# A change to a kernel

A Trainium2 kernel in Tile. Each change is traced through the code before it is run; then its result is given, and at the end why.

## The inputs

From the reference program:

~~~python
D_MODEL = 1024
BATCH = 1
SEQ = 1024
DEPTH = 2
N_MIXERS = 2
N_A_LAYERS = (DEPTH + 1) // 2
N_B_LAYERS = DEPTH // 2
RMS_EPS = 1e-6
LRU_WIDTH = D_MODEL
LRU_HEADS = 4
LRU_BLOCK = LRU_WIDTH // LRU_HEADS
CONV_WIDTH = 4
LRU_C = 8.0
RWKV_HEAD = 64
RWKV_HEADS = D_MODEL // RWKV_HEAD
DECAY_LORA = 64
AAA_LORA = 64
GATE_LORA = 128
RWKV_GN_EPS = 64e-5
MEM_LEN = 256
MEM_HEADS = 4
MEM_HEAD_DIM = D_MODEL // MEM_HEADS
D_FF = 4 * D_MODEL
kernel_name = "hybrid_rglru_rwkv7_memxattn"
~~~

The reference program's inputs, by name, type and shape:

~~~text
x: float32 [1, 1024, 1024]
mem: float32 [1, 256, 1024]
ln_gains: float32 [2, 6, 1024]
mem_norm: float32 [1024]
a_conv_w: float32 [1, 4, 1024]
a_conv_b: float32 [1, 1024]
a_w_in: float32 [1, 1024, 2048]
a_b_in: float32 [1, 2048]
a_gate_w: float32 [1, 2, 4, 256, 256]
a_gate_b: float32 [1, 2, 4, 256]
a_lambda: float32 [1, 1024]
a_w_out: float32 [1, 1024, 1024]
a_b_out: float32 [1, 1024]
b_mu: float32 [1, 6, 1024]
b_w_rkv: float32 [1, 3, 1024, 1024]
b_w0: float32 [1, 1024]
b_w1: float32 [1, 1024, 64]
b_w2: float32 [1, 64, 1024]
b_a0: float32 [1, 1024]
b_a1: float32 [1, 1024, 64]
b_a2: float32 [1, 64, 1024]
b_g1: float32 [1, 1024, 128]
b_g2: float32 [1, 128, 1024]
b_k_k: float32 [1, 1024]
b_k_a: float32 [1, 1024]
b_r_k: float32 [1, 16, 64]
b_gn_g: float32 [1, 1024]
b_gn_b: float32 [1, 1024]
b_w_o: float32 [1, 1024, 1024]
c_w_q: float32 [2, 1024, 1024]
c_w_kv: float32 [2, 1024, 2048]
c_w_o: float32 [2, 1024, 1024]
m_w_up: float32 [2, 1024, 4096]
m_w_down: float32 [2, 4096, 1024]
~~~

## The kernel

This version passes the check below. Parts that the changes do not touch are left out, as marked.

~~~python
from contextlib import ExitStack, contextmanager
import concourse.bass as bass
import concourse.tile as tile
from concourse import mybir
from concourse.masks import make_identity
F32 = mybir.dt.float32
F32R = mybir.dt.float32r
AF = mybir.ActivationFunctionType
ALU = mybir.AluOpType
AX = mybir.AxisListType
PSUM = bass.MemoryType.PSUM
DRAM = bass.MemoryType.DRAM
BUFS = {"u": 45}
LATE = 12
FETCH = (0, 2)
HALVES = 6
START = (1, 2, 2)
UP = (2, 2)
DOWN = (2, 2)
DSUMS = {"t1": ((0, 0), (0, 1), (0, 0)), "t2": ((0, 0), (1, 1), (0, 0)),
         "t3": ((0, 1), (1, 1), (0, 1)), "t4": ((1, 0), (1, 0), (0, 0))}
ROOM = {"w": 2}
MAKE = (4, 5)
D = 1024
KT = 8
EPS = 1e-6
class Nothing:
    def __getattr__(self, name):
        return self
    def __getitem__(self, key):
        return self
    def __call__(self, *a, **k):
        return self
    def __iter__(self):
        return iter([self, self])
class Net:
    def __init__(self, ctx, tc, I, plan=None):
# ... lines 38 to 45 left out
        self.I = I
# ... lines 47 to 52 left out
        self.cpool = ctx.enter_context(tc.tile_pool(name="cp", bufs=1))
        self.up = ctx.enter_context(tc.tile_pool(name="up", bufs=1))
        self.zp = ctx.enter_context(tc.tile_pool(name="zp", bufs=1))
        self.sp = ctx.enter_context(tc.tile_pool(name="sp", bufs=24))
        self.stack_a = self.stack_b = None
        self.psum_layout("pairs")
        self.dp = ctx.enter_context(tc.tile_pool(name="dp", bufs=1, space=DRAM))
# ... lines 60 to 70 left out
    def pin(self, ins):
        return self.tc.keep_in_program_order(ins)
    @contextmanager
    def behind(self):
        with ExitStack() as stack:
            if not self.rec:
                last = {i.engine: i for i in self.nc.cur_bb.bb.instructions}
                for i in last.values():
                    stack.enter_context(self.tc.issue_after(i))
            yield
    @contextmanager
    def line(self, name):
        with ExitStack() as stack:
            if not self.rec:
                last = self.lines.setdefault(name, {})
                for i in last.values():
                    stack.enter_context(self.tc.issue_after(i))
                given = self.nc.cur_bb.bb.instructions
                n = len(given)
            yield
            if not self.rec:
                for i in given[n:]:
                    last[i.engine] = i
    def nm(self, s):
        self.n += 1
        return f"{s}{self.n}"
    def const(self, shape, name):
        return self.cpool.tile(shape, F32, name=name, tag=name)
    def unit(self, dt=F32, tag="u"):
        return self.up.tile([128, 1024], dt, name=self.nm(tag), tag=tag, bufs=BUFS[tag])
    def half_big(self, shape, dt=F32):
        return self.zp.tile([128] + shape, dt, name=self.nm("z"), tag="z", bufs=2)
    def big(self, shape=(8, 512)):
        return [self.half_big(list(shape)) for _ in range(2)]
    def small(self, n=4):
        return self.sp.tile([128, 4], F32, name=self.nm("s"), tag="s")[:, :n]
    def psum_layout(self, kind):
# ... lines 108 to 110 left out
        def pool(stack, bufs):
            return stack.enter_context(self.tc.tile_pool(name=self.nm("pm"), bufs=bufs, space=PSUM))
# ... lines 113 to 121 left out
    def psum(self):
        return self.pp.tile([128, 1024], F32, name=self.nm("p"), tag="p")
    def bank(self, n=0):
        if self.rec:
            return Nothing()
        return self.pqs[n % len(self.pqs)].tile([128, 512], F32, name=self.nm("q"), tag="q")
    def dram(self, shape, dt=F32):
        n = self.nm("d")
        return self.dp.tile(shape, dt, name=n, tag=n)
    def cols(self):
        nc, I = self.nc, self.I
# ... lines 133 to 136 left out
        def add(name, ap, n):
            nonlocal pos
            rows.append((ap.rearrange("a (k p) -> (a k) p", p=128), pos, n * 8))
            self.coli[name] = pos
            pos += n * 8
# ... lines 142 to 157 left out
    def cols_fill(self, queue, upto):
        nc = self.nc
        t = self.unit()
        start = self.col_rows[0][1]
        o = 0
        while self.col_rows and self.col_rows[0][1] + self.col_rows[0][2] <= upto:
            ap, pos, n = self.col_rows.pop(0)
            queue.dma_start(t[o:o + n, 0:128], ap)
            o += n
        p = self.part()
        nc.tensor.transpose(p[:, :o], t[:o, 0:128], self.ident[:o, :o])
        nc.vector.tensor_copy(self.colt[:, start:start + o], p[:, :o])
    def col(self, name, k):
        i = self.coli[name] + k
        return self.colt[:, i:i + 1]
    def colv(self, name, n=8):
        i = self.coli[name]
        return self.colt[:, i:i + n]
    def bcast(self, row):
        t = self.unit()
        self.nc.sync.dma_start(t, row.partition_broadcast(128))
        return t
    def split(self, src, h=None, l=None, view=None, eng=None):
        h = self.unit(F32R) if h is None else h
        l = self.unit(F32R) if l is None else l
        hv, lv = (h, l) if view is None else (view(h), view(l))
        self.nc.scalar.copy(hv, src)
        (eng or self.nc.vector).tensor_tensor(lv, src, hv, ALU.subtract)
        return h, l
# ... lines 187 to 209 left out
    def take(self, desc):
        if self.rec:
            self.plan.append(desc)
            return Nothing(), Nothing()
        i = self.taken
        assert self.plan[i][0] == desc[0], (self.plan[i], desc)
        self.taken += 1
        self.fetch(i)
        return self.parts.pop(i)
    def fetch(self, i):
        if self.rec:
            return
        while self.within(i, self.loaded, self.depth + self.ahead):
            self.raws[self.loaded] = self.load(self.plan[self.loaded])
            self.loaded += 1
            self.advance(i)
        self.advance(i)
    def within(self, i, j, room):
        return j < len(self.plan) and sum(ROOM.get(e[0], 1) for e in self.plan[i + 1:j + 1]) <= room
    def advance(self, i):
        while self.split_done < self.loaded and self.within(i, self.split_done, self.depth):
            j = self.split_done
            raw = self.raws.pop(j)
            kind = self.plan[j][0]
            if kind == "w":
                self.parts[j] = raw, self.split(raw[0])
            else:
                self.parts[j] = self.split(raw)
            self.split_done += 1
    def part(self):
        return self.bank() if self.pqs else self.psum()[:, 0:512]
    def halves(self):
        if self.pqs:
            return [self.bank(n) for n in range(2)]
        p = self.psum()
        return [p[:, 0:512], p[:, 512:1024]]
    def wf(self, w, f):
        return self.take(("f", w[:, f * 128:f * 128 + 128]))
    def wk(self, rows):
        return self.take(("k", rows if isinstance(rows, list) else [rows]))
    def mm3(self, o, a, b, first, last, **kw):
        ah, al = a
        bh, bl = b
        mm = self.nc.tensor.matmul
        mm(o, ah, bh, start=first, stop=False, **kw)
        mm(o, ah, bl, start=False, stop=False, **kw)
        mm(o, al, bh, start=False, stop=last, **kw)
    def rstd(self, src, junk, n=D, eps=EPS, ss=None):
        nc = self.nc
        if ss is None:
            ss = self.small(1)
            nc.scalar.activation(junk, src, AF.Square, accum_out=ss)
        v = self.small(1)
        nc.gpsimd.tensor_scalar(v, ss, 1.0 / n, eps, ALU.mult, ALU.add)
        r = self.small(1)
        nc.gpsimd.tensor_tensor(r, v, self.nhalf[:, :1], ALU.pow)
        return r
    def prenorm_tile(self, x):
        o = self.unit()
        r = self.rstd(x, o)
        self.nc.vector.tensor_scalar(o, x, r, None, ALU.mult)
        return o
    def half(self, n=512, tiles=None):
        m = 1024 // n
        c = KT // m
        tiles = [self.unit(F32R) for _ in range(2 * c)] if tiles is None else tiles
        h, l = tiles[:c], tiles[c:]
        at = lambda t, k: t[k // m][:, (k % m) * n:(k % m) * n + n]
        return [(at(h, k), at(l, k)) for k in range(KT)]
# ... lines 279 to 319 left out
        def parts(name, ts, big=False):
            if big:
                z = self.half_big([4, 1024], F32R)
                st = [z[:, i, :] for i in range(4)]
            else:
                st = [self.unit(F32R) for _ in range(4)]
            for i, t in enumerate(ts):
                self.split(t, st[i], st[2 + i])
            at = lambda o, k: st[o + k // 2][:, (k % 2) * 512:(k % 2) * 512 + 512]
            B[name] = [(at(0, k), at(2, k)) for k in range(4)]
# ... lines 330 to 337 left out
        def sums(name, to, x, y):
            if name == "t2":
                to.extend(self.unit() for _ in range(2))
            for o, m, n in zip(to, x, y):
                nc.vector.tensor_tensor(o, m, n, ALU.subtract)
            parts(name, to)
# ... lines 344 to 374 left out
    def make(self, w, i):
        if i >= len(MAKE):
            self.depth, self.ahead = 2, 0
            self.fetch(self.taken - 1)
            return
        self.depth, self.ahead = 0, 2
        two, first = self.take(("w", w, i))
        self.made[i] = two, first, self.combine_w(two, first)
    def product(self, o, a, b, first, last):
        h, l = a
        for k in range(4):
            ks = slice(k * 128, k * 128 + 128)
            self.mm3(o, (h[:, ks], l[:, ks]), b[k], first and k == 0, last and k == 3, skip_group_check=True)
    def cphase(self, w, n, B, func, evac, then=None, ahead=2):
# ... lines 389 to 407 left out
        def finish(i):
            x, c0, c1, two, first = st[i]
            st[i] = x, [], c0, c1, self.made.pop(i)[2] if i in self.made else self.combine_w(two, first)
        def p6(x, y, c0, c1, A, at):
            self.product(x, A["s2"], B["t2"], False, False)
            nc.scalar.copy(c0[:, b], x)
        def p5(x, y, c0, c1, A, at):
            y.append(self.bank(1 if at < ahead else place(at)))
            self.product(y[0], A["s1"], B["t1"], True, False)
            nc.scalar.copy(c1[:, b], y[0])
        def p7(x, y, c0, c1, A, at):
            self.product(x, A["s3"], B["t3"], False, False)
            nc.vector.tensor_add(c1[:, b], c1[:, b], x)
        def p3(x, y, c0, c1, A, at):
            self.product(y[0], A["s4"], B["b22"], False, True)
            nc.vector.tensor_add(c0[:, b], c0[:, b], y[0])
        def p4(x, y, c0, c1, A, at):
            self.product(x, A["a22"], B["t4"], False, True)
            nc.scalar.activation(c1[:, a], x, func or AF.Copy)
        def end(i):
            c0, c1 = st.pop(i)[2:4]
            if func is not None:
                nc.scalar.activation(c0, c0, func)
                nc.scalar.activation(c1[:, b], c1[:, b], func)
            behind.append(evac(i, c0, c1))
        behind = []
        def rest():
            while behind:
                behind.pop(0)()
        def narrow(i):
            if i >= n - 2:
                self.depth, self.ahead = 2 * (n - 1 - i), 0
        def together(two, mid=lambda: None, late=lambda: None, third=None):
# ... lines 441 to 461 left out
        def second_half():
            self.psum_layout("banks")
            self.catch_up()
# ... lines 465 to 495 left out
    def tile_of(self, z):
        return lambda tt: z[tt // 4][:, :, (tt % 4) * 128:(tt % 4) * 128 + 128]
    def tphase(self, rows, z, post, mid=None):
        zs = {}
        def zsplit(tt):
            if tt < 8:
                zs[tt] = self.split(z(tt), view=lambda t: t.rearrange("p (k t) -> p k t", t=128))
# ... lines 503 to 518 left out
    def catch_up(self):
        while self.later:
            self.later.pop(0)()
# ... lines 522 to 527 left out
        def turn(xs, hf):
            if combine:
                return self.combine_in(xs, hf, nextg, xt)
            xt.append(self.transpose_in(xs, nextg, None if raw is None else (lambda k: raw[hf][:, k, :]),
                                        copies=range(0, KT, 1 + hf)))
        todo, held = {}, {}
        def fetch(tt):
            if tt < 8 and tt not in held:
                held[tt] = self.unit()
                nc.sync.dma_start(held[tt], xsrc[tt * 128:tt * 128 + 128, :])
# ... lines 538 to 558 left out
                def third():
                    nc.vector.tensor_scalar(o, x, rn, None, ALU.mult)
                    st["xs"].append(o)
                    if tt % 4 == 3:
                        self.later.append(lambda xs=st["xs"]: turn(xs, tt // 4))
                        st["xs"] = []
                todo[tt, 2] = third
            todo[tt, 1] = second
        def post(tt, src, ss=None):
            self.catch_up()
            first(tt, src, ss)
            for t, n in ((tt - 1, 1), (tt - 2, 2)) + (((tt, 1), (tt - 1, 2), (tt, 2)) if tt == 7 or mlp and tt == 3 else ()):
                if (t, n) in todo:
                    todo.pop((t, n))()
        return post, xt
    def head(self, x, g, raw=None, beside=(0, 0)):
        xt = []
        ts = [self.unit() for _ in range(8)]
        for i, t in enumerate(ts):
            self.nc.sync.dma_start(t, x[i * 128:i * 128 + 128, :])
        for hf in range(2):
            xs = [self.prenorm_tile(t) for t in ts[hf * 4:hf * 4 + 4]]
            self.memkv(0, beside[hf])
            xt.append(self.transpose_in(xs, g, None if raw is None else (lambda k: raw[hf][:, k, :])))
        return xt
    def lncol(self, layer, i):
        return self.coli["ln"] + (layer * 6 + i) * 8
# ... lines 586 to 601 left out
        nc, I = self.nc, self.I
# ... lines 603 to 607 left out
        def u_head(hd):
            def evac(f, p):
                k = f - 8
                u = self.unit()
                nc.scalar.activation(u, p, AF.Identity, bias=self.col("b_in", f))
                c = self.unit()
                cw = lambda tap: self.col("conv_w", tap * 8 + k)
                nc.vector.tensor_scalar(c, u, cw(3), self.col("conv_b", k), ALU.mult, ALU.add)
                for s in (1, 2, 3):
                    nc.vector.scalar_tensor_tensor(c[:, s:], u[:, :1024 - s], cw(3 - s), c[:, s:], ALU.mult, ALU.add)
                conv[k] = (c, *self.split(c))
            self.fphase(w_in, [8 + 2 * hd, 9 + 2 * hd], xt, evac)
# ... lines 620 to 652 left out
        def y_tiles(fs):
            def evac(f, p):
                y = self.unit()
                nc.scalar.activation(y, p, AF.Gelu_apprx_tanh, bias=self.col("b_in", f))
                ys[f] = y
            self.fphase(w_in, fs, xt, evac)
        def mix(f):
            y, h = ys.pop(f), hs.pop(f)
            for hf in range(2):
                s = slice(hf * 512, hf * 512 + 512)
                nc.vector.tensor_mul(z[hf][:, f, :], y[:, s], h[:, s])
# ... lines 664 to 672 left out
        def post_b(tt, p):
            t = self.unit()
            nc.vector.tensor_add(t, p, bb)
            post(tt, t)
# ... lines 677 to 679 left out
    def memory(self):
        nc, I = self.nc, self.I
        ts = self.mem
        self.mtd = self.dram([4, 128, 1024])
        self.kvd = [self.dram([8, 128, 512]) for _ in range(2)]
        self.kv_done = [0, 0]
        self.kv_store = None
        tiles = [self.unit(F32R) for _ in range(4)]
        self.mt = self.half(256, tiles)
        self.transpose_in([self.prenorm_tile(t) for t in ts], self.coli["mem_norm"], dst=self.mt)
        self.mt_tiles = tiles
    def memory_out(self):
        for i, t in enumerate(self.mt_tiles):
            self.pin(self.nc.sync.dma_start(self.mtd[i], t.bitcast(F32)))
    def memory_again(self):
        tiles = [self.unit(F32R) for _ in range(4)]
        for i, t in enumerate(tiles):
            self.nc.gpsimd.dma_start(t, self.mtd[i])
        self.mt = self.half(256, tiles)
# ... lines 699 to 724 left out
    def kv_flush(self):
        if self.kv_store is not None:
            d, t = self.kv_store
            self.pin(self.nc.sync.dma_start(d, t[:, 0:512]))
            self.kv_store = None
# ... lines 730 to 744 left out
    def xattn(self, layer, xt, post, mid):
        nc, I = self.nc, self.I
        q, kv = {}, []
        def evac(i, c0, c1):
            def rest():
                for j, c in enumerate((c0, c1)):
                    q[2 * i + j] = self.split(c)
                if i == 2:
                    kv.extend(self.kv_load(layer))
                    kv[0][0] = self.split(kv[0][0])
            return rest
# ... lines 756 to 796 left out
        def flip(e):
            h, l = self.unit(F32R), self.unit(F32R)
            for mt, p in enumerate(self.halves()):
                s = slice(mt * 512, mt * 512 + 512)
                for i in range(4):
                    nc.tensor.transpose(p[:, i * 128:i * 128 + 128],
                                        e[:, i * 256 + mt * 128:i * 256 + mt * 128 + 128], self.ident)
                self.split(p, h[:, s], l[:, s])
            return h, l
        def values(hd, hf, pt):
            ph, pl = pt
            for j, p in enumerate(self.halves()):
                c = slice(hd * 256 + j * 128, hd * 256 + j * 128 + 128)
                for mt in range(2):
                    s = slice(mt * 512, mt * 512 + 512)
                    vh, vl = vt[mt]
                    self.mm3(p, (vh[:, c], vl[:, c]), (ph[:, s], pl[:, s]), mt == 0, mt == 1)
                nc.scalar.copy(z[hf][:, 2 * hd + j, :], p)
        steps = [(hd, hf) for hd in range(4) for hf in range(2)]
# ... lines 816 to 831 left out
    def mlp(self, layer, xt, raw, post, late=None):
        nc, I = self.nc, self.I
# ... lines 834 to 842 left out
            def sums():
                r11, r21 = [half(c0)[:, e] for e in range(2)]
                r12, r22 = [half(c1)[:, e] for e in range(2)]
                st = [self.unit() for _ in range(2)]
                s1, s2, s3, s4 = [half(t)[:, e] for t in st for e in range(2)]
                tt = nc.gpsimd.tensor_tensor
                tt(s1, r21, r22, ALU.add)
                tt(s2, s1, r11, ALU.subtract)
                nc.gpsimd.dma_start(to[:, 3:5], half(st[0]))
                tt(s3, r11, r21, ALU.subtract)
                tt(s4, r12, s2, ALU.subtract)
                nc.gpsimd.dma_start(to[:, 5:7], half(st[1]))
            return sums
        self.depth, self.ahead = UP
        left, right = slice(0, 512), slice(512, 1024)
        steps = (("p1", 0, "b11", "x", True, False, ((0, left, True),)),
                 ("p2", 1, "b21", "z", True, True, ((0, left, False),)),
                 ("p5", 3, "t1", "y", True, False, ((1, right, True),)),
                 ("p6", 4, "t2", "x", False, False, ((0, right, True),)),
                 ("p3", 6, "b22", "y", False, True, ((0, right, False),)),
                 ("p7", 5, "t3", "x", False, False, ((1, right, False),)),
                 ("p4", 2, "t4", "x", False, True, ((1, left, True),)))
        seq = [(g, *s) for g in range(4) for s in steps]
        rows, blocks, ops = {}, {}, {}
        def weights(g):
            v = down[g * 1024:g * 1024 + 1024, :].rearrange("(j e p) (n c) -> e n p j c", e=2, p=128, n=2)
            f = rows[g] = {}
            for e, n in ((0, 0), (1, 0), (0, 1), (1, 1)):
                f[e, n] = [self.unit() for _ in range(2)]
                for i, t in enumerate(f[e, n]):
                    nc.sync.dma_start(t.rearrange("p (j c) -> p j c", j=2), v[e, n, :, 2 * i:2 * i + 2, :])
        def block(m):
            if m < len(seq):
                g, _, qa = seq[m][:3]
                blocks[m] = [self.unit() for _ in range(2)]
                for i, t in enumerate(blocks[m]):
                    nc.sync.dma_start(t.rearrange("p (j c) -> p j c", j=2), spill[g][:, qa, 2 * i:2 * i + 2, :])
        def sums(m):
            if m >= len(seq) or seq[m][3] not in DSUMS:
                return []
            f = rows[seq[m][0]]
            o, x, y = DSUMS[seq[m][3]]
            return [lambda i=i: nc.vector.tensor_sub(f[o][i], f[x][i], f[y][i]) for i in range(2)]
        def parts(m):
            if m >= len(seq):
                return []
            ab = ops[m] = [], []
            name = seq[m][3]
            fs = rows[seq[m][0]][DSUMS[name][0] if name in DSUMS else {"b11": (0, 0), "b21": (1, 0), "b22": (1, 1)}[name]]
            return [lambda o=o, t=t: o.append(self.split(t)) for o, ts in zip(ab, (blocks.pop(m), fs)) for t in ts]
        def loads():
            block(0)
            weights(0)
            block(1)
        def first():
            for work in parts(0):
                work()
# ... lines 900 to 904 left out
        for m, (g, name, qa, qb, bank, begins, ends, to) in enumerate(seq):
# ... lines 906 to 913 left out
            A, B = ops.pop(m)
            work = [w for i in soon(m, 24) for w in parts(i)] + [w for i in soon(m, 23) for w in sums(i + 1)]
            line = lambda: self.line("down")
            for p in range(4):
# ... lines 918 to 921 left out
                if begins:
                    ps[bank, p] = self.bank(p + 1)
                o = ps[bank, p]
                for j in range(4):
                    at = slice((j % 2) * 512 + p * 128, (j % 2) * 512 + p * 128 + 128)
                    bt = slice((j % 2) * 512, (j % 2) * 512 + 512)
                    self.mm3(o, [t[:, at] for t in A[j // 2]], [t[:, bt] for t in B[j // 2]],
                             begins and j == 0, ends and j == 3, skip_group_check=True)
                with line():
                    for e, s, new in to:
# ... lines 932 to 956 left out
                        late.pop(0)
TURNS = [[f] for f in range(6)] + [[6, 7]]
SL, SO, ST = (2, 5, 8, 9), (2, 5, 8, 9), (6, 9, 12, 13)
ML, ME, MS = range(9, 17), range(10, 18), range(11, 19)
SE = [lambda nc: nc.gpsimd] * 3 + [lambda nc: nc.vector]
MQ = lambda nc, f: nc.sync if f < 4 else nc.gpsimd
DA = (2, 1)
LD = 3
POST = lambda nc: nc.vector
LC = 0.5 * 0.6065306597126334
def rwkv_consts(self):
    nc = self.nc
    c = self.const
    self.omu = c([128, 48], "omu")
    nc.vector.tensor_scalar(self.omu, self.colv("mu", 48), -1.0, 1.0, ALU.mult, ALU.add)
    self.w0h = c([128, 8], "w0h")
    nc.vector.tensor_scalar(self.w0h, self.colv("w0"), 0.5, None, ALU.mult)
    self.a0h = c([128, 8], "a0h")
    nc.vector.tensor_scalar(self.a0h, self.colv("a0"), 0.5, None, ALU.mult)
    self.kah = c([128, 8], "kah")
    nc.vector.tensor_scalar(self.kah, self.colv("k_a"), 0.5, None, ALU.mult)
    self.kam = c([128, 8], "kam")
    nc.vector.tensor_scalar(self.kam, self.colv("k_a"), -1.0, 1.0, ALU.mult, ALU.add)
    self.nkk = c([128, 8], "nkk")
    nc.vector.tensor_scalar(self.nkk, self.colv("k_k"), -1.0, None, ALU.mult)
    self.ind = c([128, 2], "ind")
    nc.gpsimd.memset(self.ind, 0.0)
    nc.gpsimd.memset(self.ind[0:64, 0:1], 1.0)
    nc.gpsimd.memset(self.ind[64:128, 1:2], 1.0)
    self.id64 = c([128, 64], "id64")
    nc.vector.tensor_add(self.id64, self.ident[:, 0:64], self.ident[:, 64:128])
    self.mask = c([128, 128], "mask")
    nc.gpsimd.memset(self.mask, 1.0)
    for h in range(2):
        r = slice(h * 64, h * 64 + 64)
        for i in range(2):
            m = self.mask[r, i * 64:i * 64 + 64]
            nc.gpsimd.affine_select(m, m, pattern=[[1, 64]], base=i - 1,
                                    channel_multiplier=-1, compare_op=ALU.is_ge, fill=0.0)
    self.db = c([128, 256], "db")
    self.pc = c([128, 128], "pc")
    self.ones = c([128, 128], "ones")
    nc.gpsimd.memset(self.ones, 0.0)
    for h in range(2):
        nc.gpsimd.memset(self.ones[h * 64:h * 64 + 64, h * 64:h * 64 + 64], 1.0)
    self.ones_r = self.cpool.tile([128, 128], F32R, name="ones_r", tag="ones_r")
    nc.vector.tensor_copy(self.ones_r, self.ones)
    self.center = c([128, 128], "center")
    nc.vector.scalar_tensor_tensor(self.center, self.ones, -1.0 / 64, self.ident, ALU.mult, ALU.add)
def rwkv_make_mix(self, X, i, hf, out, js=range(KT // 2)):
    nc = self.nc
    def parts(m):
        h, l = self.split(m)
        out.extend((h[:, s], l[:, s]) for s in (slice(0, 512), slice(512, 1024)))
    ms = []
    for j in js:
        m = self.unit()
        for k in (2 * j, 2 * j + 1):
            o = (k % 2) * 512
            mu = self.col("mu", i * 8 + k)
            nc.scalar.activation(m[:, o:o + 512], X[hf][:, k, :], AF.Copy, scale=self.omu[:, i * 8 + k:i * 8 + k + 1])
            if hf:
                nc.scalar.activation(m[:, o:o + 1], X[0][:, k, 511:512], AF.Identity, scale=mu, bias=m[:, o:o + 1])
            nc.vector.scalar_tensor_tensor(m[:, o + 1:o + 512], X[hf][:, k, :511], mu, m[:, o + 1:o + 512], ALU.mult, ALU.add)
        ms.append(m)
        if len(ms) > 1:
            parts(ms.pop(0))
    parts(ms.pop(0))
def rwkv_lora_weights(self, parts, out):
    nc = self.nc
    raw = self.unit()
    rv = raw.rearrange("p (k c) -> p k c", c=128)
    now, prev = self.unit(), self.unit()
    o = 0
    for w, mu, n in parts:
        nc.sync.dma_start(rv[:, :, o:o + n], w.rearrange("(k p) c -> p k c", p=128))
        o += n
    yield
    o = 0
    for w, mu, n in parts:
        cs = slice(o, o + n)
        i = self.coli["mu"] + mu * 8
        for dst, m in ((now, self.omu[:, mu * 8:mu * 8 + 8]), (prev, self.colt[:, i:i + 8])):
            nc.vector.tensor_tensor(dst.rearrange("p (k c) -> p k c", c=128)[:, :, cs], rv[:, :, cs],
                                    m.unsqueeze(2).broadcast_to([128, 8, n]), ALU.mult)
        o += n
        yield
# ... lines 1044 to 1046 left out
def rwkv_early(self, out):
    I = self.I
    rwkv_consts(self)
    yield
    for parts in ([(I["b_w1"][0], 1, 64), (I["b_a1"][0], 4, 64)], [(I["b_g1"][0], 5, 128)]):
        out.append([])
        yield from rwkv_lora_weights(self, parts, out[-1])
def rwkv(self, X, xt, lw_wa, lw_g, post, mid):
    nc, I = self.nc, self.I
    mm = nc.tensor.matmul
    hgd = self.dram([128, 1024])
    Vd = self.dram([1024, 2, 512])
# ... lines 1059 to 1061 left out
    MVd, STd = (self.dram([128, 8, 2, 1024]) for _ in range(2))
    Mod = self.dram([8, 2, 32, 16, 32])
    Ld = self.dram([4, 2, 2, 2, 16, 32, 32])
    Xd = self.dram([4, 2, 2, 2, 16, 32, 32])
    Xnd = self.dram([8, 2, 16, 32, 32])
# ... lines 1067 to 1073 left out
    for hf in range(2):
        o = hf * 512
        for lw, sh, hid in maps:
            ps = [self.bank() for _ in range(2)]
            for (wh, wl), p in zip(lw, ps):
                for k in range(KT):
# ... lines 1080 to 1097 left out
    stmp = [self.sp.tile([128, 256], F32, name=self.nm("w"), tag="w", bufs=2) for _ in range(2)]
    d01 = self.unit()
    nc.gpsimd.memset(d01, 1.0)
    nc.gpsimd.memset(d01[:, ::64], 0.0)
    ch = lambda t: t.rearrange("p (c t) -> p c t", t=64)
    hr = [slice(0, 64), slice(64, 128)]
    dk, st_k, mg, sol, ld, sm, xts = {}, {}, {}, {}, {}, {}, {}
    def decay(f):
# ... lines 1106 to 1108 left out
        for hf in range(2):
            s = slice(hf * 512, hf * 512 + 512)
            ps = [self.bank() for _ in range(2)]
            for n, (i, j) in enumerate(((0, 0), (0, 1), (1, 0))):
                for p, r in zip(ps, hr):
                    with self.line("decay"):
                        mm(p, wa2[i][r, cs], hwa[j][r, s], start=n == 0, stop=n == 2)
            for t, p, b in zip((lw, a), ps, (self.w0h, self.a0h)):
                nc.scalar.activation(t[:, s], p, AF.Tanh, bias=c1(b), scale=0.5)
# ... lines 1118 to 1122 left out
        IP = self.unit()
        nc.vector.tensor_tensor_scan(IP, d01, lw, 0.0, ALU.mult, ALU.add)
        P = lw
# ... lines 1126 to 1128 left out
        nc.scalar.copy(self.pc.rearrange("p (c q) -> p c q", q=8)[:, :, f], P[:, 63::64])
        dk[f] = a, P, IP
    def prep_head(f, pk):
        a, P, IP = dk[f]
        at = self.unit()
        nc.scalar.activation(at, pk, AF.Copy, scale=self.nkk[:, f:f + 1])
        nc.vector.tensor_mul(IP, IP, pk)
        dk[f] = a, P, IP, at
    def prep_rest(f):
        a, P, IP, at = dk.pop(f)
        kp = self.unit()
        nc.scalar.activation(kp, a, AF.Identity, scale=self.col("k_a", f), bias=self.kam[:, f:f + 1])
        sq = self.unit()
        nc.scalar.activation(sq, at, AF.Square)
        nc.vector.scalar_tensor_tensor(a, a, self.col("k_k", f), IP, ALU.mult, ALU.mult)
        nc.vector.tensor_mul(ch(at)[:, :, 1:], ch(at)[:, :, 1:], ch(P)[:, :, :63])
        nc.sync.dma_start(MVd[:, f, 0, :], at)
        nc.vector.tensor_mul(kp, kp, IP)
        for h in range(2):
            nc.sync.dma_start(STd[hr[h], f, h, :], a[hr[h], :])
            nc.sync.dma_start(STd[hr[h], f, 1 - h, :], kp[hr[h], :])
        st_k[f] = sq, a, at
    def prep(f, pk):
        prep_head(f, pk)
        if f < 6:
            prep_rest(f)
        if f == 7:
            rwkv_make_mix(self, X, 0, 0, xr[0], range(2, 4))
            gram(5)
            rwkv_make_mix(self, X, 0, 1, xr[1])
            prep_rest(6)
    def sums(f):
        ps = sm[f] = self.bank()
        for tt in range(8):
            self.between.append(lambda tt=tt: mm(ps[:, tt * 2:tt * 2 + 2], st_k[f][0][:, tt * 128:tt * 128 + 128], self.ind,
                                                 start=True, stop=True))
    def gram(f):
        sq, a, at = st_k.pop(f)
        ps = sm.pop(f)
        d2 = self.sp.tile([128, 16], F32, name=self.nm("d2"), tag="d2", bufs=3)
        nc.vector.tensor_scalar(d2.rearrange("p (h t) -> p h t", h=2), ps[:, 0:16].rearrange("p (t h) -> p h t", h=2), 1e-24, None, ALU.max)
        nc.vector.reciprocal(d2, d2)
        for par in range(2):
            for h in range(2):
                nc.sync.dma_start(self.db[h * 64:h * 64 + 64, f * 16 + par * 8:f * 16 + par * 8 + 8],
                                  d2[par * 64:par * 64 + 64, h * 8:h * 8 + 8])
        mt = self.unit()
        dv = self.db[:, f * 16:f * 16 + 16].rearrange("p (a t) -> p t a", a=2)
        for e in range(2):
            pg = self.bank()
            for c in range(8):
                s = slice(c * 64, c * 64 + 64)
                sc = slice(e * 512 + c * 64, e * 512 + c * 64 + 64)
                for h in range(2):
                    rs = slice(h * 64, h * 64 + 64)
                    mm(pg[rs, s], a[rs, sc], at[rs, sc], start=True, stop=True)
            nc.vector.tensor_tensor(mt[:, e * 512:e * 512 + 512].rearrange("p (t a i) -> p t a i", a=2, i=64),
                                    pg.rearrange("p (t a i) -> p t a i", a=2, i=64),
                                    dv[:, e * 4:e * 4 + 4].unsqueeze(3).broadcast_to([128, 4, 2, 64]), ALU.mult)
        for h in range(2):
            for b in range(2):
                rs = slice(h * 64 + b * 32, h * 64 + b * 32 + 32)
                nc.sync.dma_start(Ld[f // 2, b, f % 2, h].rearrange("c s t -> s c t"), ch(mt)[rs, :, b * 32:b * 32 + 32])
            nc.sync.dma_start(Mod[f, h], ch(mt)[h * 64:h * 64 + 32, :, 32:64])
    def solve_load(q):
        sol[q] = L, xt_ = [self.unit() for _ in range(2)]
        (nc.sync if q == 3 else nc.gpsimd).dma_start(L, Ld[q].rearrange("b q h c s t -> (b q h c) (s t)"))
        SE[q](nc).memset(xt_, 0.0)
        SE[q](nc).memset(xt_[:, ::33], 1.0)
    def solve(q):
        L, xt_ = sol[q]
        eng = SE[q](nc)
        tmp = stmp[q == 3]
        Lv = L.rearrange("p (s t) -> p s t", t=32)
        xv_ = xt_.rearrange("p (j t) -> p j t", t=32)
        def one(s):
            n, m = s + 1, 31 - s
            tv = tmp[:, :n * m].rearrange("p (j t) -> p j t", t=m)
            with (self.behind() if q == 3 else ExitStack()):
                eng.tensor_tensor(tv, xv_[:, 0:n, s:s + 1].broadcast_to([128, n, m]),
                                  Lv[:, s:s + 1, s + 1:].broadcast_to([128, n, m]), ALU.mult)
                eng.tensor_tensor(xv_[:, 0:n, s + 1:], xv_[:, 0:n, s + 1:], tv, ALU.add)
        for s in range(31):
            if q == 3:
                self.between.append(lambda s=s: one(s))
            else:
                one(s)
    def solve_store(q):
        L, xt_ = sol.pop(q)
        nc.scalar.copy(L[0:64].rearrange("p (s j) -> p s j", j=32), xt_[0:64].rearrange("p (j s) -> p s j", s=32))
        nc.sync.dma_start(Xd[q].rearrange("b q h c s t -> (b q h c) (s t)"), xt_)
        nc.sync.dma_start(Xnd[2 * q:2 * q + 2].rearrange("q h c s t -> (q h c) (s t)"), L[0:64])
    def merge_load(f):
        dma = MQ(nc, f).dma_start
        XT = self.unit()
        (nc.vector if f < 4 else nc.gpsimd).memset(XT, 0.0)
        XN = self.unit()
        xc = ch(XT)
        for h in range(2):
            for b in range(2):
                rs = slice(h * 64 + b * 32, h * 64 + b * 32 + 32)
                dma(xc[rs, :, b * 32:b * 32 + 32], Xd[f // 2, b, f % 2, h].rearrange("c s t -> s c t"))
            dma(XN[h * 64:h * 64 + 32, 0:512].rearrange("p (c t) -> p c t", t=32), Xnd[f, h].rearrange("c s t -> s c t"))
            dma(XN[h * 64:h * 64 + 32, 512:1024].rearrange("p (c t) -> p c t", t=32), Mod[f, h])
        mg[f] = XN, XT
    def merge(f):
        XN, XT = mg.pop(f)
        xc = ch(XT)
        r0 = [slice(h * 64, h * 64 + 32) for h in range(2)]
        r1 = [slice(h * 64 + 32, h * 64 + 64) for h in range(2)]
        ps = self.bank()
        for c in range(16):
            s = slice(c * 32, c * 32 + 32)
            for h in range(2):
                mm(ps[r1[h], s], XN[r0[h], 512 + c * 32:544 + c * 32], XN[r0[h], s], start=True, stop=True, tile_position=(h * 64, h * 64 + 32))
        for h in range(2):
            nc.scalar.copy(XN[r1[h], 512:1024], ps[r1[h], :])
        ps = self.bank()
        for c in range(16):
            s = slice(c * 32, c * 32 + 32)
            for h in range(2):
                mm(ps[r0[h], s], XN[r1[h], 512 + c * 32:544 + c * 32], xc[r1[h], c, 32:64],
                   start=True, stop=True, tile_position=(h * 64 + 32, h * 64))
        for h in range(2):
            nc.scalar.copy(xc[r0[h], :, 32:64], ps[r0[h], :].rearrange("p (c t) -> p c t", t=32))
        xts[f] = XT
    def merge_store(f):
        MQ(nc, f).dma_start(XTd[:, f, :], xts.pop(f))
    def aside(step):
        for fn, steps in ((solve_load, SL), (solve, SO), (solve_store, ST), (merge, ME), (merge_load, ML), (merge_store, MS)):
            for i, at in enumerate(steps):
                if at == step:
                    with (self.behind() if fn != solve else ExitStack()):
                        fn(i)
    self.depth, self.ahead = DA
    decay(0)
    for i, fs in enumerate(TURNS):
        for f in TURNS[i + 1] if i < 6 else []:
            decay(f)
        if len(fs) > 1:
            self.later.append(lambda: rwkv_make_mix(self, X, 0, 0, xr[0], range(2)))
        if i:
            sums(fs[0] - 1)
        self.depth, self.ahead = DA if i != 5 else (DA[0], DA[1] + 1)
        self.fphase(I["b_w_rkv"][0, 1], fs, xk, prep)
        if 0 < i < 6:
            gram(fs[0] - 1)
        aside(i)
    def early(f):
        ld[f] = self.unit()
        nc.sync.dma_start(ld[f], Pd[f * 128:f * 128 + 128, :])
    def evac_r(f, p):
        r = ld.pop(f)
        nc.vector.tensor_mul(r, r, p)
        nc.sync.dma_start(MVd[:, f, 1, :], r)
    for i, fs in enumerate([[0, 1], [2], [3], [4], [5], [6, 7]]):
        for f in fs:
            early(f)
        if i == 5:
            self.later.append(lambda: rwkv_make_mix(self, X, 3, 0, xv[0], range(3)))
        if i in (1, 2):
            sums(5 + i)
        self.depth, self.ahead = DA if i != 4 else (DA[0], DA[1] + 1)
        self.fphase(I["b_w_rkv"][0, 0], fs, xr, evac_r, spread=i == 0)
        if i == 0:
            prep_rest(7)
        if i in (1, 2):
            gram(5 + i)
        aside(len(TURNS) + i)
    rwkv_make_mix(self, X, 3, 0, xv[0], range(3, 4))
    rwkv_make_mix(self, X, 3, 1, xv[1])
    lowr = self.half_big([4, 1024], F32R)
    raw = self.unit()
    nc.sync.dma_start(raw, hgd)
    hg = self.split(raw, lowr[:, 0, :], lowr[:, 1, :])
    raw = self.unit()
    nc.sync.dma_start(raw, I["b_g2"][0])
    g2 = self.split(raw, lowr[:, 2, :], lowr[:, 3, :])
    vk = []
    sv0 = [self.unit() for _ in range(2)]
    def evac_v(f, p):
        cs = slice(f * 128, f * 128 + 128)
        vt = self.unit()
        nc.scalar.copy(vt, p)
        if f == 1:
            self.depth, self.ahead = DA
            with self.behind():
                self.advance(self.taken - 1)
        pr, kp = ld.pop(f)
        nc.vector.scalar_tensor_tensor(pr, pr, self.col("r_k", f), kp, ALU.mult, ALU.mult)
        prs = self.split(pr)
        if f % 2 == 0:
            vk[:] = [self.unit() for _ in range(2)]
        for e in range(2):
            pt = self.bank()
            for i in range(4):
                tt = e * 4 + i
                mm(pt[:, i * 128:i * 128 + 128], vt[:, tt * 128:tt * 128 + 128], self.center, start=True, stop=True)
            nc.scalar.copy(vk[e].rearrange("p (t h g i) -> p t h g i", h=2, g=2, i=64)[:, :, :, f % 2, :],
                           pt.rearrange("p (t h i) -> p t h i", h=2, i=64))
            if f % 2 and e == 0:
                for d in range(2):
                    for h in range(2):
                        nc.sync.dma_start(sv0[d][hr[1 - h], h * 512 + (f - 1) * 64:h * 512 + (f + 1) * 64],
                                          vk[0].rearrange("p (t h i) -> p t h i", h=2, i=128)[hr[d], 0, h, :])
            if f % 2:
                for h in range(2):
                    nc.sync.dma_start(Vd[e * 512:e * 512 + 512, h, (f - 1) * 64:(f + 1) * 64].rearrange("(t p) i -> p t i", p=128),
                                      vk[e].rearrange("p (t h i) -> p t h i", h=2, i=128)[:, :, h, :])
        g1 = self.unit()
        for e in range(2):
            s = slice(e * 512, e * 512 + 512)
            bp = self.bank()
            for i in range(2):
                mm(bp, self.ones_r, prs[i][:, s], start=i == 0, stop=i == 1)
            nc.vector.tensor_mul(vt[:, s], vt[:, s], bp)
            gp = self.bank()
            self.mm3(gp, (g2[0][:, cs], g2[1][:, cs]), (hg[0][:, s], hg[1][:, s]), True, True)
            nc.scalar.activation(g1[:, s], gp, AF.Copy, scale=self.col("gn_g", f))
            nc.vector.scalar_tensor_tensor(vt[:, s], vt[:, s], self.col("gn_b", f), gp, ALU.add, ALU.mult)
# ... lines 1349 to 1351 left out
    def early(f):
        cs = slice(f * 128, f * 128 + 128)
        ld[f] = [self.unit() for _ in range(2)]
        nc.sync.dma_start(ld[f][0], MVd[:, f, 1, :])
        for h in range(2):
            nc.sync.dma_start(ld[f][1][hr[h], :], STd[hr[h], f, 1 - h, :])
    svv = lambda t: t.rearrange("p (h q i) -> p q h i", q=8, h=2)
    heads = [(q, h) for q in range(4) for h in range(2)]
    cst, prs, z, mvb = {}, {}, [], []
    def load(n):
# ... lines 1362 to 1378 left out
        for e in range(2):
            c, cs = 2 * n + e, slice(e * 64, e * 64 + 64)
            cst[c] = dict(st=[t[:, e] for t in sts], mv=mv[:, :, :, cs],
                          pcs=pcs[:, e], pcc=self.pc[:, c * 8:c * 8 + 8].unsqueeze(2), gw=[])
    def load_solved(n):
        if n >= 8:
            return
        xu = self.unit().rearrange("p (q t) -> p q t", t=128)
        nc.sync.dma_start(xu, XTd[:, :, n * 128:n * 128 + 128])
        for e in range(2):
            cst[2 * n + e].update(xt=xu[:, :, e * 64:e * 64 + 64])
    def load_late(n):
# ... lines 1391 to 1394 left out
        for e in range(2):
            sv = sv0[e] if n == 0 else self.unit()
            for h in range(2 if n else 0):
                nc.sync.dma_start(sv[hr[1 - h], h * 512:h * 512 + 512], Vd[n * 128 + e * 64:n * 128 + e * 64 + 64, h, :])
            svs.append(svv(sv))
        gs = [self.unit().rearrange("p (k t) -> p k t", t=128) for _ in range(2)]
# ... lines 1401 to 1404 left out
    def scan_scale(c):
        if c >= 15:
            return
        s = cst[c]
        s["sc"] = self.unit()
        scv = s["sc"].rearrange("p (q w t) -> p q w t", q=8, w=2)
        for g in range(2):
            qs = slice(4 * g, 4 * g + 4)
            nc.gpsimd.tensor_tensor(scv[:, qs], s["st"][g], s["pcc"][:, qs].unsqueeze(3).broadcast_to([128, 4, 2, 64]), ALU.mult)
    def scan_gram(c, g):
        if c >= 16:
            return
        s = cst[c]
        s["pv", g] = [self.bank(h).rearrange("p (q w) -> p q w", q=4) for h in range(2)]
        for q in range(4):
            for h in range(2):
                with self.line("gram"):
                    mm(s["pv", g][h][:, q, :], s["st"][g][hr[h], q].rearrange("p w t -> p (w t)"), s["mv"][hr[h], 4 * g + q],
                       start=True, stop=True)
    def scan_mask(c, g):
        if c >= 16:
            return
        s = cst[c]
        pv = s.pop(("pv", g))
        gw = self.unit().rearrange("p (q h w) -> p q h w", q=4, h=2)
        for h in range(2):
            nc.vector.tensor_tensor(gw[:, :, h, :], pv[h], self.mask.unsqueeze(1).broadcast_to([128, 4, 128]), ALU.mult)
            nc.scalar.copy(gw[hr[h], :, h, 0:64], s["mv"][hr[h], 4 * g:4 * g + 4, 0, :])
        s["gw"].append(gw)
    def scan_keys(c, g):
        if c >= 15:
            return
        s = cst[c]
        if not g:
            s["gk"] = self.unit().rearrange("p (q h i) -> p q h i", q=8, h=2)
        tp = self.bank(g).rearrange("p (q h i) -> p q h i", q=4, h=2)
        for q in range(4):
            nc.tensor.transpose(tp[:, q].rearrange("p h i -> p (h i)"), s["sc"][:, (4 * g + q) * 128:(4 * g + q) * 128 + 128], self.ident)
        nc.scalar.copy(s["gk"][:, 4 * g:4 * g + 4], tp)
    yq = lambda t: t.rearrange("p (q i) -> p q i", i=64)
    over = lambda t: t.unsqueeze(2).broadcast_to([128, 8, 64])
    def post_var(c):
        s = cst[c]
        y = s["y"]
        var = s["n"] = self.sp.tile([128, 8], F32, name=self.nm("g8"), tag="g8", bufs=8)
        for q in range(8):
            nc.scalar.activation(y[:, 512 + q * 64:576 + q * 64], y[:, q * 64:q * 64 + 64], AF.Square,
                                 accum_out=var[:, q:q + 1])
        nc.gpsimd.tensor_scalar(var, var, 1.0 / 64, 64e-5, ALU.mult, ALU.add)
        nc.gpsimd.tensor_tensor(var, var, self.nhalf[:, :8], ALU.pow)
    def post_norm(c):
        s = cst[c]
        y, var = s["y"], s["n"]
        POST(nc).tensor_tensor(yq(y[:, 0:512]), yq(y[:, 0:512]), over(var), ALU.mult)
    def flip_out(c):
        s = cst.pop(c)
        y, (g1, g2) = s["y"], s["gs"]
        p = self.bank(c + 1)
        for q in range(4):
            nc.tensor.transpose(p[:, q * 128:q * 128 + 128], y[:, q * 128:q * 128 + 128], self.ident)
        if c % 2 == 0:
            z.append(self.unit().rearrange("p (k t) -> p k t", t=128))
        t = slice((c % 2) * 64, (c % 2) * 64 + 64)
        o = z[-1][:, :, t]
        nc.vector.tensor_mul(o, p.rearrange("p (k t) -> p k t", t=64), g1[:, :, t])
        nc.gpsimd.tensor_add(o, o, g2[:, :, t])
# ... lines 1471 to 1497 left out
    for h in range(2):
        nc.gpsimd.memset(cst[0]["sv"][hr[h], :, h, :], 0.0)
    for c in range(16):
        if c == 15:
# ... lines 1502 to 1509 left out
        sv, mv, pcc, xtc, pcs = s["sv"], s["mv"], s["pcc"], s["xt"], s["pcs"]
        dbv = self.db[:, 0:128].rearrange("p (q a t) -> p q a t", a=2, t=8)[:, :, c % 2, c // 2:c // 2 + 1]
        W, U, S, wsb = [], [], [], []
        y = self.unit()
        yp = self.bank(c)
        Y = yp.rearrange("p (q i) -> p q i", i=64)
        def values(m):
            ph = self.bank(m)
            reg = [ph[:, x * 256:x * 256 + 256].rearrange("p (q i) -> p q i", i=64) for x in range(2)]
            W.append(reg[0]); U.append(reg[1]); S.append(reg[0])
            for q, h in heads:
                mm(W[m][hr[h], q, :], s["gw"][m][:, q, h, 0:64], sv[:, m * 4 + q, h, :], start=True, stop=True)
            w_ = y[:, 512 + m * 256:768 + m * 256].rearrange("p (q i) -> p q i", i=64)
            nc.scalar.copy(w_, W[m])
            wsb.append(w_)
        def decayed(m):
            for h in range(2):
                nc.gpsimd.tensor_tensor(pcs[hr[h], m * 4:m * 4 + 4, :], sv[hr[h], m * 4:m * 4 + 4, h, :],
                                        pcc[hr[h], m * 4:m * 4 + 4].broadcast_to([64, 4, 64]), ALU.mult)
        def from_state(m):
            for q, h in heads:
                mm(Y[hr[h], m * 4 + q, :], mv[hr[h], m * 4 + q, 1, :], sv[hr[h], m * 4 + q, h, :],
                   start=(m == 0 and q == 0), stop=False)
        def solved(m):
            qs = slice(m * 4, m * 4 + 4)
            for q, h in heads:
                mm(U[m][hr[h], q, :], xtc[hr[h], m * 4 + q, :], wsb[m][hr[h], q, :], start=True, stop=True)
            for h in range(2):
                nc.vector.tensor_tensor(sv[hr[h], qs, h, :], U[m][hr[h]], dbv[hr[h], qs].broadcast_to([64, 4, 64]), ALU.mult)
        def update(m):
            qs = slice(m * 4, m * 4 + 4)
            for q, h in heads:
                mm(S[m][hr[h], q, :], s["gk"][:, m * 4 + q, h, :], sv[:, m * 4 + q, h, :], start=True, stop=True)
            for h in range(2):
                nc.vector.tensor_add(cst[c + 1]["sv"][hr[h], qs, h, :], pcs[hr[h], qs, :], S[m][hr[h]])
        def output():
            for m in range(2):
                for q, h in heads:
                    mm(Y[hr[h], m * 4 + q, :], s["gw"][m][:, q, h, 64:128], sv[:, m * 4 + q, h, :], start=False,
                       stop=(m == 1 and q == 3))
            nc.scalar.copy(y[:, 0:512], yp)
            s["y"] = y
# ... lines 1552 to 1612 left out
def kernel(**inputs):
# ... lines 1614 to 1617 left out
    arrays, I = {}, {}
    for name in inputs:
        a = np.ascontiguousarray(inputs[name])
        arrays["in_" + name] = a
        I[name] = nc.dram_tensor("in_" + name, a.shape, mybir.dt.from_np(a.dtype), kind="ExternalInput").ap()
    out = nc.dram_tensor("out", (1, 1024, 1024), F32, kind="ExternalOutput").ap()
# ... lines 1624 to 1631 left out
~~~

## The check

Each version is built for the chip and then run in the instruction-level simulator with its race detector on. The run must end, and the outputs must be finite and agree with the reference within bounds. A version can fail by a data race, a semaphore race, a deadlock, NaN or inf, wrong values, a read of memory that it has not written, or a refusal by the build. The simulator fills memory that was never written with NaN and refuses most reads of bytes that still belong to an earlier tile. Tile gives a tile its slot at its first write; tiles of one tag take their slots in the order in which the code first writes them, while other ready work may be reordered; a deadlock over slots is found when the kernel is built.

## Change 1, to the kernel above

~~~diff
--- before.py
+++ after.py
@@ -993,7 +993,8 @@
             m = self.mask[r, i * 64:i * 64 + 64]
             nc.gpsimd.affine_select(m, m, pattern=[[1, 64]], base=i - 1,
                                     channel_multiplier=-1, compare_op=ALU.is_ge, fill=0.0)
-    self.db = c([128, 256], "db")
+    self.db = c([128, 128], "db")
+    self.d2 = c([128, 128], "d2")
     self.pc = c([128, 128], "pc")
     self.ones = c([128, 128], "ones")
     nc.gpsimd.memset(self.ones, 0.0)
@@ -1165,31 +1166,25 @@
     def gram(f):
         sq, a, at = st_k.pop(f)
         ps = sm.pop(f)
-        d2 = self.sp.tile([128, 16], F32, name=self.nm("d2"), tag="d2", bufs=3)
+        d2 = self.d2[:, f * 16:f * 16 + 16]
         nc.vector.tensor_scalar(d2.rearrange("p (h t) -> p h t", h=2), ps[:, 0:16].rearrange("p (t h) -> p h t", h=2), 1e-24, None, ALU.max)
         nc.vector.reciprocal(d2, d2)
-        for par in range(2):
-            for h in range(2):
-                nc.sync.dma_start(self.db[h * 64:h * 64 + 64, f * 16 + par * 8:f * 16 + par * 8 + 8],
-                                  d2[par * 64:par * 64 + 64, h * 8:h * 8 + 8])
         mt = self.unit()
-        dv = self.db[:, f * 16:f * 16 + 16].rearrange("p (a t) -> p t a", a=2)
-        for e in range(2):
-            pg = self.bank()
-            for c in range(8):
-                s = slice(c * 64, c * 64 + 64)
-                sc = slice(e * 512 + c * 64, e * 512 + c * 64 + 64)
-                for h in range(2):
-                    rs = slice(h * 64, h * 64 + 64)
-                    mm(pg[rs, s], a[rs, sc], at[rs, sc], start=True, stop=True)
-            nc.vector.tensor_tensor(mt[:, e * 512:e * 512 + 512].rearrange("p (t a i) -> p t a i", a=2, i=64),
-                                    pg.rearrange("p (t a i) -> p t a i", a=2, i=64),
-                                    dv[:, e * 4:e * 4 + 4].unsqueeze(3).broadcast_to([128, 4, 2, 64]), ALU.mult)
+        mv_ = mt.rearrange("p (h c t) -> p h c t", h=2, t=64)
+        pg = [self.bank() for _ in range(2)]
+        for c in range(8):
+            for par, h in ((0, 0), (1, 1), (1, 0), (0, 1)):
+                sc = slice((2 * c + par) * 64, (2 * c + par) * 64 + 64)
+                mm(pg[h][hr[par], c * 64:c * 64 + 64], a[hr[h], sc], at[hr[h], sc], start=True, stop=True, tile_position=(h * 64, par * 64))
         for h in range(2):
-            for b in range(2):
-                rs = slice(h * 64 + b * 32, h * 64 + b * 32 + 32)
-                nc.sync.dma_start(Ld[f // 2, b, f % 2, h].rearrange("c s t -> s c t"), ch(mt)[rs, :, b * 32:b * 32 + 32])
-            nc.sync.dma_start(Mod[f, h], ch(mt)[h * 64:h * 64 + 32, :, 32:64])
+            nc.vector.tensor_tensor(mv_[:, h], pg[h].rearrange("p (c t) -> p c t", t=64),
+                                    d2[:, h * 8:h * 8 + 8].unsqueeze(2).broadcast_to([128, 8, 64]), ALU.mult)
+        for h in range(2):
+            for par in range(2):
+                for b in range(2):
+                    rs = slice(par * 64 + b * 32, par * 64 + b * 32 + 32)
+                    nc.sync.dma_start(Ld[f // 2, b, f % 2, h, par::2].rearrange("c s t -> s c t"), mv_[rs, h, :, b * 32:b * 32 + 32])
+                nc.sync.dma_start(Mod[f, h, :, par::2], mv_[par * 64:par * 64 + 32, h, :, 32:64])
     def solve_load(q):
         sol[q] = L, xt_ = [self.unit() for _ in range(2)]
         (nc.sync if q == 3 else nc.gpsimd).dma_start(L, Ld[q].rearrange("b q h c s t -> (b q h c) (s t)"))
@@ -1294,6 +1289,11 @@
             prep_rest(7)
         if i in (1, 2):
             gram(5 + i)
+        if i == 3:
+            for par in range(2):
+                for h in range(2):
+                    nc.sync.dma_start(self.db.rearrange("p (f a t) -> p f a t", a=2, t=8)[hr[h], :, par],
+                                      self.d2.rearrange("p (f h t) -> p f h t", h=2, t=8)[hr[par], :, h])
         aside(len(TURNS) + i)
     rwkv_make_mix(self, X, 3, 0, xv[0], range(3, 4))
     rwkv_make_mix(self, X, 3, 1, xv[1])
~~~

### Trace

1. The diff, hunk by hunk.
- Hunk 1: `db` shrinks from [128, 256] to [128, 128]; a new constant tile `d2` [128, 128] joins `cpool`.
- Hunk 2a: `d2` in `gram(f)` becomes columns f*16..f*16+15 of `self.d2`; the pool tag "d2" and four DMAs into `db` per f go.
- Hunk 2b: two banks `pg[h]` are taken together; matmuls carry `tile_position=(h * 64, par * 64)`; the scale reads `d2` directly; `mt` is laid out `p h c t`.
- Hunk 2c: stores to `Ld` and `Mod` use the chunk slice `par::2`.
- Hunk 3: four DMAs `d2` to `db` at i == 3 of the second loop.

2. The layout of `d2`. `sums(f)` writes `ps[:, tt*2:tt*2+2]` from `sq[:, tt*128:tt*128+128]` and `self.ind`: partition is the token within tile tt, the column is the head. After the rearrange, `d2[p, h*8+t]` belongs to token t*128+p, head h. Partitions par*64..par*64+63 are chunk 2t+par. f = 7 ends at column 128, the edge of the tile.

3. Does the scale meet the right row? The matmul writes `pg[h][hr[par], c*64:c*64+64]` from `a[hr[h], sc]`, with sc chunk 2c+par. Output partition par*64+i is token i of chunk 2c+par, i.e. token c*128+par*64+i. The multiplier `d2[:, h*8+c]` at that partition is token c*128+par*64+i of head h. c=0, par=1, h=0: sc 64..127, d2 column 0, partitions 64..127. c=3, par=0, h=1: sc 384..447, column 11. c=7, par=1, h=1: sc 960..1023, column 15. The old code scaled chunk e*8+2t+a with `db[h*64+i, f*16+a*8+e*4+t]`, the same number.

4. Are both banks fully written? For each c the four pairs cover (par, h) in {0,1}², so each bank gets 128 partitions × 512 columns. Every matmul has `start=True, stop=True`, overwrites its own columns, and nothing accumulates. The Trainium skill, PSUM — Partial Sum Buffer, states that the first-matmul flag clears bits and not data, so earlier blocks survive.

5. Tile positions. The Trainium skill, TensorE: Matmul & The Clock Gate, requires the row to equal the operands' start partition and the column to equal the output's. Operands start at h*64, the output at par*64: `(h * 64, par * 64)` matches for all four pairs, K = M = 64.

6. Do two row tiles write one bank? The row tile is h*64 and the bank is `pg[h]`: (0,0) row 0 to pg[0], (1,1) row 64 to pg[1], (1,0) row 0 to pg[0] upper half, (0,1) row 64 to pg[1] lower half. Each bank sees one row tile only; the two column tiles write disjoint quadrants. The index `pg[h]` with `h * 64` closes the question.

7. Can two banks be live at once? `self.bank()` twice draws from `pqs[0]`, tag "q". The first writes go pg[0], then pg[1], and in code order the vector read of pg[0] follows all 32 matmuls, so in that order two slots are held together. The buffer count in `psum_layout` is left out. What else holds a "q" slot then: `ps` of `sums(f)` is read by the first `tensor_scalar` of `gram(f)`, which does not depend on `pg`, and the next `sums` comes later in code. `decay` holds `ps = [self.bank() for _ in range(2)]` with interleaved matmuls over both, kept in that order by `self.line("decay")`, so `pqs[0]` has at least two slots. Banks of `decay(f+1)` and `merge` are evacuated within those functions. `fphase` is left out; `gram(5)` runs inside its evacuation, after `prep_head` has read `pk`, and those reads do not wait on `pg`. The printed lines form no cycle.

8. The vector multiply. Inputs: `pg[h]` in PSUM, the broadcast `d2` in SBUF, output `mv_[:, h]` [128, 8, 64] fp32 in SBUF. One PSUM input, all starting at partition 0. Its vector neighbours are `reciprocal(d2, d2)` before it and the second multiply; the read after write on `d2` is a tile dependency that Tile tracks. Two multiplies fill all 1024 columns of `mt`.

9. The stores. `Ld[f//2, b, f%2, h]` is [16 c, 32 s, 32 t]; `par::2` leaves [8, 32, 32], rearranged to s c t = [32, 8, 32]. The source `mv_[rs, h, :, b*32:b*32+32]` is [32, 8, 32] with rows par*64+b*32.., the diagonal block b of chunk 2c+par. `Mod[f, h]` is [32, 16, 32]; `[:, par::2]` is [32, 8, 32], from rows par*64..+31, columns 32..63, the upper off-diagonal block as before. par = 0, 1 cover all 16 chunks, each element once, with contiguous 128-byte runs. A stepped slice appears in passing code on SBUF (`d01[:, ::64]`); here the step falls on a middle DRAM dimension, count (16−par+1)//2 = 8 for both, last index 14 or 15, in bounds. `solve_load` and `merge_load` stay at their steps: SL = 2, 5, 8, 9 follows gram(1) at step 2, gram(3) at 4, gram(5) at 6, gram(7) at step 9 before `aside(9)`.

10. Is `d2` complete at i == 3? gram(0..4) run at i = 1..5 of the first loop, gram(5) in `prep(7)`, gram(6) and gram(7) at i = 1, 2 of the second. All 128 columns are written before the copy.

11. The copy into `db`. Destination `[hr[h], :, par]` is [64, f 8, t 8] at columns f*16+par*8+t; source `[hr[par], :, h]` is [64, 8, 8] at f*16+h*8+t. This equals the removed DMAs for all f at once. Partitions come from dimension 0 only; four DMAs write disjoint quarters and fill the tile. 512 runs of 32 bytes each, far under the descriptor limit.

12. Readers of `db`. With `dv` gone, the printed reader is `self.db[:, 0:128]` in the scan, after the copy in program order and inside the new width. No printed line touched columns 128..255. Parts of the scan and `load` are left out.

13. Removed waits and space. The removed DMAs ordered `d2` to `db` to the multiply; the multiply now depends on `d2` directly. The sync queue loses four and gains six DMAs per gram. SBUF: `db` −512 B, `d2` +512 B per partition, the "d2" tag is freed, so the total does not grow.

14. Weighing. Indices, coverage, tile positions and write-before-read all close. The riskiest new access is the interleaved row-tile matmul stream, closed by `pg[h]` pairing with row `h * 64`; second is the two-slot hold, bounded by the pair in `decay`. The forecast is a pass.

Verdict before the run: it passes the check (chance of passing: 85 in 100).

### Result

The version passed the check. It also gave the right result on a Trainium2 chip.

## Why change 1 passed

A near version failed with a data race:

~~~text
PsumBankConflict: PSUM bank conflict (core 0): PE WRITE(q1774_10789) and the earlier PE WRITE(q1774_10789) both use PSUM bank 0, partitions 64-95, and nothing orders them: the earlier instruction is PE instruction #6481 and engine PE is only synchronized with PE instructions through #6417. PSUM collision: two Tensor Engine matmuls from different row tiles (stationary operands at SBUF partitions 64 and 0, tiling mode 64x64) write the same PSUM bank quadrant (partitions 64-127 and 64-127) without ordering. The PE array runs different row tiles of one tiling mode concurrently; on trn2 this is NRT error 1004 (PSUM_COLLISION) at 4 or more fp32 columns per matmul and silently wrong sums at 1-2 col [cut]
~~~

From that version to this one:

~~~diff
--- before.py
+++ after.py
@@ -1171,21 +1171,19 @@
         nc.vector.reciprocal(d2, d2)
         mt = self.unit()
-        mv_ = mt.rearrange("p (c h t) -> p c h t", h=2, t=64)
-        dv = d2.rearrange("p (h t) -> p t h", h=2)
-        for e in range(2):
-            pg = self.bank()
-            for c in range(4):
-                for par, h in ((0, 0), (1, 1), (1, 0), (0, 1)):
-                    s = slice((2 * c + h) * 64, (2 * c + h) * 64 + 64)
-                    sc = slice(e * 512 + (2 * c + par) * 64, e * 512 + (2 * c + par) * 64 + 64)
-                    mm(pg[hr[par], s], a[hr[h], sc], at[hr[h], sc], start=True, stop=True, tile_position=(h * 64, par * 64))
-            nc.vector.tensor_tensor(mv_[:, e * 4:e * 4 + 4], pg.rearrange("p (c h t) -> p c h t", h=2, t=64),
-                                    dv[:, e * 4:e * 4 + 4].unsqueeze(3).broadcast_to([128, 4, 2, 64]), ALU.mult)
+        mv_ = mt.rearrange("p (h c t) -> p h c t", h=2, t=64)
+        pg = [self.bank() for _ in range(2)]
+        for c in range(8):
+            for par, h in ((0, 0), (1, 1), (1, 0), (0, 1)):
+                sc = slice((2 * c + par) * 64, (2 * c + par) * 64 + 64)
+                mm(pg[h][hr[par], c * 64:c * 64 + 64], a[hr[h], sc], at[hr[h], sc], start=True, stop=True, tile_position=(h * 64, par * 64))
+        for h in range(2):
+            nc.vector.tensor_tensor(mv_[:, h], pg[h].rearrange("p (c t) -> p c t", t=64),
+                                    d2[:, h * 8:h * 8 + 8].unsqueeze(2).broadcast_to([128, 8, 64]), ALU.mult)
         for h in range(2):
             for par in range(2):
                 for b in range(2):
                     rs = slice(par * 64 + b * 32, par * 64 + b * 32 + 32)
-                    nc.sync.dma_start(Ld[f // 2, b, f % 2, h, par::2].rearrange("c s t -> s c t"), mv_[rs, :, h, b * 32:b * 32 + 32])
-                nc.sync.dma_start(Mod[f, h, :, par::2], mv_[par * 64:par * 64 + 32, :, h, 32:64])
+                    nc.sync.dma_start(Ld[f // 2, b, f % 2, h, par::2].rearrange("c s t -> s c t"), mv_[rs, h, :, b * 32:b * 32 + 32])
+                nc.sync.dma_start(Mod[f, h, :, par::2], mv_[par * 64:par * 64 + 32, h, :, 32:64])
     def solve_load(q):
         sol[q] = L, xt_ = [self.unit() for _ in range(2)]
~~~

The weakest place is the new matmul stream in `gram`. In the passing kernel both heads share one `pg`, but `mm(pg[rs, s], a[rs, sc], at[rs, sc], ...)` ties output partitions to operand partitions, so each row tile keeps its own quadrants. The change puts outputs at `hr[par]` and operands at `hr[h]`, so each half of the partitions is written from row 0 and from row 64.

The deciding rule comes from the message and from the Trainium skill, PSUM — Partial Sum Buffer: different row tiles of one tiling mode run concurrently, and two of them writing one bank × quadrant unordered collide.

`pg = [self.bank() for _ in range(2)]` with `pg[h][hr[par], c * 64:c * 64 + 64]` and `tile_position=(h * 64, par * 64)` keeps it right: each bank receives one row tile only, and its two column tiles write disjoint partitions.

The near version took one `pg = self.bank()` per `e` and separated the heads only by columns, `(2 * c + h) * 64`. Its message names stationary operands at partitions 64 and 0 writing partitions 64-127 of tile q1774_10789. That is likely pair (1, 1) followed by (1, 0) at the first c, since (0, 0) and (1, 1) touch different halves. The present version also gave the right result on the chip.

The trace in hindsight. The forecast was right. Step 6 decided it: bank `pg[h]` pairs with row `h * 64`, and the near version failed where that pairing was missing. Step 7 rested on left-out lines (`psum_layout`, `fphase`) and inferred two slots from `decay`; the completed build settles that no slot deadlock arises. Step 12 rested on left-out parts of the scan and `load`; the pass settles that the narrower `db` and its later fill suffice. Step 9's `par::2` slice on DRAM is settled by the build and the right values on the chip.

To carry over. When a change lets a tiled matmul's output partitions differ from its operand partitions, list for each PSUM bank and quadrant which row positions write it; unordered matmuls from two row tiles of one tiling mode that write the same quadrant need separate banks, since separate columns do not keep them apart.
